# A change to a kernel

A Trainium2 kernel in Tile. Each change is traced through the code before it is run; then its result is given, and at the end why.

## The inputs

From the reference program:

~~~python
D_MODEL = 1024
BATCH = 1
SEQ = 256
DEPTH = 1
RWKV_HEADS = 8
RWKV_HD = 64
RWKV_W = RWKV_HEADS * RWKV_HD
DECAY_LORA = 64
ICLR_LORA = 64
VRES_LORA = 32
GATE_LORA = 128
LNX_EPS = 64e-5
SB_HEADS = 8
SB_HD = 64
SB_W = SB_HEADS * SB_HD
SB_BLOCK = 128
MEM_LEN = 256
MEM_HEADS = 4
MEM_HD = 128
MEM_W = MEM_HEADS * MEM_HD
N_BRANCH = 3
BRANCH_W = 512
D_FF = 2816
CONV_W = 3
NORM_EPS = 1e-6
RWKV_SPLITS = (RWKV_W, RWKV_W, RWKV_W, DECAY_LORA, ICLR_LORA, GATE_LORA)
RWKV_COLS = sum(RWKV_SPLITS)
IN_COLS = RWKV_COLS + 3 * SB_W + MEM_W + N_BRANCH * D_MODEL
DEPTH_2 = 2
N_A = DEPTH_2 // 2
N_B = DEPTH_2 - N_A
M_HEADS = 4
M_DQK = 128
M_DV = D_MODEL // M_HEADS
M_CHUNK = 64
M_SPLITS = [M_HEADS * M_DQK, 2 * M_HEADS * M_DQK, 2 * M_HEADS * M_DQK + M_HEADS * M_DV,
            2 * M_HEADS * M_DQK + 2 * M_HEADS * M_DV, 2 * M_HEADS * M_DQK + 2 * M_HEADS * M_DV + M_HEADS]
M_IN = 2 * M_HEADS * M_DQK + 2 * M_HEADS * M_DV + 2 * M_HEADS
A_HEADS = 8
MOBA_TOPK = 3
def setup_inputs(seed=0):
    out = dict(first_inputs(seed))
    for name, value in second_inputs(seed + 1).items():
        if name != "x":
            out[name + "_2"] = value
    return out
def setup_inputs(seed=0):
    import zlib
    import numpy as np
    out = dict(_drawn_inputs(seed))
    spreads = {}
    factors = {'decay_w2': 6.812,
     'iclr_a0': 4.123,
     'k_k': 4.18,
     'k_a': 2.86,
     'lnx_g': 3.355,
     'lnx_b': 8.0,
     'sb_q_norm_g': 6.12,
     'sb_k_norm_g': 5.764,
     'mem_norm_g': 8.0,
     'mem_q_norm_g': 8.0,
     'mem_k_norm_g': 8.0,
     'conv_b': 3.658,
     'a_h_norm_2': 5.182,
     'kv_norm_2': 8.0,
     'k_norm_2': 8.0,
     'b_norm_2': 8.0,
     'b_q_norm_2': 8.0,
     'f_conv_b_2': 6.134}
    for name, (base, spread) in spreads.items():
        noise = np.random.default_rng([zlib.crc32(name.encode()), seed]).standard_normal(out[name].shape)
        drawn = base * np.exp(spread * noise) if base else spread * noise
        out[name] = __import__('jax').numpy.asarray(drawn.astype(out[name].dtype))
    for name, factor in factors.items():
        out[name] = (out[name] * factor).astype(out[name].dtype)
    return out
~~~

## The kernel

This version passes the check below. Parts that the changes do not touch are left out, as marked.

~~~python
import math
from contextlib import ExitStack
import numpy as np
import concourse.bass as bass
import concourse.tile as tile
from concourse import mybir
F32 = mybir.dt.float32
F32R = mybir.dt.float32r
I32 = mybir.dt.int32
AF = mybir.ActivationFunctionType
OP = mybir.AluOpType
AX = mybir.AxisListType
PSUM = bass.MemoryType.PSUM
T = 256
D = 1024
KD = D // 128
# ... lines 17 to 33 left out
def _up(w, gate_first):
    t = _fp(w).reshape(2, NJ, KD, 128, 128)
    if not gate_first:
        t = t[::-1]
    t = t.transpose(1, 0, 2, 3, 4).reshape(-1, KD, 128, 128)
    return np.concatenate([p.reshape(-1, 128, 128) for p in (t[:HEAD, :6], t[:HEAD, 6:], t[HEAD:])], axis=0)
RWKV_ORDER = [12, 13, 4, 5, 6, 7] + [b + p for p in range(4) for b in (0, 8)]
def weight_tiles(i):
    w_in = i["w_in"][0]
    rw = _fp(w_in[:, :1792]).reshape(14, KD, 128, 128)[RWKV_ORDER].reshape(-1, 128, 128)
    kv = i["w_mem_kv"][0].reshape(KD, 128, 8, 128).transpose(0, 2, 1, 3).reshape(-1, 128, 128)
    out = [kv, rw, _tp(w_in[:, 3328:3840]), _tp(w_in[:, 1792:3328])]
    for n in (2, 1, 0):
        g = _fp(w_in[:, 3840 + n * D:3840 + (n + 1) * D]).reshape(KD, KD, 128, 128)
        b = _fp(i["w_branch"][0, n]).reshape(KD, 4, 128, 128)
        out.append(g[0])
        for m in range(KD):
            out += ([g[m + 1]] if m + 1 < KD else []) + [b[m]]
# ... lines 52 to 68 left out
def vec_list(i):
# ... lines 70 to 80 left out
    return [
        ("norm1_g", _cols(i["norm1_g"])), ("mem_norm_g", _cols(i["mem_norm_g"])),
# ... lines 83 to 99 left out
def const_list():
# ... lines 101 to 108 left out
    out.append(("sbmask", np.where(strict, BIG, -BIG)))
    a = np.arange(64)
    st = (a[:, None] < a[None]).astype(np.float64)
    inc = (a[:, None] <= a[None]).astype(np.float64)
    ev = np.concatenate([st, inc], axis=1)
    od = np.concatenate([inc, st], axis=1)
    out.append(("scmask", np.concatenate([np.tile(ev, (2, 1)), np.tile(od, (2, 1))], axis=1)))
# ... lines 116 to 134 left out
def pack(inputs):
# ... lines 136 to 142 left out
    xT = np.ascontiguousarray(i["x"][0].T.reshape(KD, 128, T).transpose(1, 0, 2))
    memT = np.ascontiguousarray(i["mem"][0].T.reshape(KD, 128, T).transpose(1, 0, 2))
    small = np.concatenate([np.concatenate([i["decay_w2"][0], i["iclr_a2"][0]], axis=0), i["gate_g2"][0]], axis=1)
# ... lines 146 to 149 left out
    cst = np.ascontiguousarray(np.concatenate([v for _, v in early], axis=1))
    cst2 = np.ascontiguousarray(np.concatenate([v for _, v in late], axis=1))
    return dict(xT=xT, memT=memT, small=np.ascontiguousarray(small), vecs=vecs, conv=conv, cst=cst, cst2=cst2, wst=wst)
class Ctx:
    pass
def body(tc, a, out, voff, coff, tap=None, upto=99):
    nc = tc.nc
    es = ExitStack()
    V, A, G, PE = nc.vector, nc.scalar, nc.gpsimd, nc.tensor
    cpool = es.enter_context(tc.tile_pool(name="cpool", bufs=1))
    wpool = es.enter_context(tc.tile_pool(name="wpool", bufs=1))
    xpool = es.enter_context(tc.tile_pool(name="xpool", bufs=1))
    spool = es.enter_context(tc.tile_pool(name="spool", bufs=2))
    dpool = es.enter_context(tc.tile_pool(name="dpool", bufs=1, space=bass.MemoryType.DRAM))
# ... lines 164 to 171 left out
        if tap is not None and name in tap:
            nc.sync.dma_start(tap[name], ap)
    first = {}
    class Stream:
# ... lines 176 to 184 left out
                src = wpool.tile([128, 1024], F32, name="wstg", bufs=3)
                nc.sync.dma_start(src, a["wst"][h])
            hi = wpool.tile([128, 1024], F32R, name="whi", bufs=3)
# ... lines 188 to 195 left out
        def fill(self, h):
            while self.nxt <= h:
                self.load(self.nxt)
                self.nxt += 1
        def take(self, n=1):
            h, o = divmod(self.pos, 8)
            self.fill(h + self.ahead)
# ... lines 203 to 208 left out
    W = Stream()
    class Flow:
        n = 0
        chains = []
        def start(self, gen, gap=0):
            c = [self.n + gap, gen]
            self.chains.append(c)
            return c
# ... lines 217 to 225 left out
                    for c in list(self.chains):
                        if c[0] <= self.n:
                            self.step(c)
        def join(self, c):
            while c in self.chains:
                self.step(c)
    flow = Flow()
    warm = cpool.tile([128, 1], F32, name="warm")
    V.memset(warm, 0.0)
    A.activation(warm, warm, AF.Tanh)
    mix = ExitStack()
    mp = mix.enter_context(tc.tile_pool(name="mix1", bufs=1))
    x0 = mp.tile([128, 8, T], F32, name="x0", tag="uv")
    mst = mp.tile([128, 2048], F32, name="mst", tag="rw_bkt")
    mt = mst.rearrange("p (k t) -> p k t", t=T)
    for h in range(3):
        fw = wpool.tile([128, 1024], F32, name="wstg", bufs=3)
        first[h] = fw
    vecs = cpool.tile(list(a["vecs"].shape), F32, name="vecs")
    cst = cpool.tile(list(a["cst"].shape), F32, name="cst")
    small = cpool.tile([128, 1024], F32, name="small")
    for q in range(4):
        o = slice(q % 2 * 512, q % 2 * 512 + 512)
        nc.sync.dma_start(first[q // 2][:, o], a["wst"][q // 2][:, o])
        nc.sync.dma_start(mt[:, 2 * q:2 * q + 2], a["memT"][:, 2 * q:2 * q + 2])
# ... lines 251 to 263 stand in the diff
    def con(n):
        o, w = coff[n]
        return cst[:, o:o + w]
    ident = con("ident")
    ones = cpool.tile([128, 1], F32, name="ones")
    V.memset(ones, 1.0)
    wz = mp.tile([128, 512], mybir.dt.bfloat16, name="wz", tag="t2", bufs=2)
    G.memset(wz, 0.0)
    def split(h, l, src, scale=None):
        if scale is None:
            A.activation(h, src, AF.Copy)
            V.tensor_tensor(l, src, h.bitcast(F32), op=OP.subtract)
        else:
            A.activation(h, src, AF.Identity, scale=scale, bias=0.0)
            V.scalar_tensor_tensor(l, src, scale, h.bitcast(F32), op0=OP.mult, op1=OP.subtract)
    def x8(name, slot):
        return xpool.tile([128, 2048], F32R, name=name, tag="x8" + slot, bufs=1)
    class Pair:
        def __init__(self, name, slots, mk=x8):
            self.h = mk(name + "h", slots[0])
            self.l = mk(name + "l", slots[1])
            self.H = self.h.rearrange("p (k t) -> p k t", t=T)
            self.L = self.l.rearrange("p (k t) -> p k t", t=T)
    class Half:
        def __init__(self, name, slot):
            t = x8(name, slot)
            v = t.rearrange("p (s k t) -> p s k t", s=2, t=T)
            self.H, self.L = v[:, 0], v[:, 1]
    def mm3(o, X, k, w, start, stop, **kw):
        hi, lo = w
        xh, xl = X.H[:, k], X.L[:, k]
        PE.matmul(o, hi, xh, start=start, stop=False, **kw)
        PE.matmul(o, hi, xl, start=False, stop=False, **kw)
        PE.matmul(o, lo, xh, start=False, stop=stop, **kw)
    def fp_tile(o, X, kn=KD):
        for k in range(kn):
            mm3(o, X, k, W.take(), k == 0, k == kn - 1)
            flow.tick()
    def fp_pairs(X, n, evac, kn=KD, first=0):
        for i in range(first, n, 2):
            ps = ps_acc()
            m = min(2, n - i)
            for j in range(m):
                fp_tile(ps[:, j * T:(j + 1) * T], X, kn)
            evac(i, m, ps.rearrange("p (j t) -> p j t", t=T))
    def tp_groups(X, *groups):
        for k in range(KD):
            for po in groups:
                hi, lo = W.take(4)
                for tt in range(2):
                    s = slice(tt * 128, (tt + 1) * 128)
                    PE.matmul(po[tt], X.H[:, k, s], hi, start=(k == 0), stop=False)
                    PE.matmul(po[tt], X.L[:, k, s], hi, start=False, stop=False)
                    PE.matmul(po[tt], X.H[:, k, s], lo, start=False, stop=(k == KD - 1))
                flow.tick(4)
    def tp_group(X):
        po = [ps_acc(), ps_acc()]
        tp_groups(X, po)
        return po
    def rsqrt(v, n, name, E=V, out=None):
        c = "r" if name[:2] == "rw" else "x"
        w = spool.tile([128, 4 * n], F32, name=name + "w", tag=f"nw{n}{c}")
        y, t, z, p = [w[:, i * n:(i + 1) * n] for i in range(4)]
        c1 = 0.703952253 * 0.375
        E.tensor_scalar(y.bitcast(I32), v.bitcast(I32), -0.5, float(0x5F1FFFF9), op0=OP.mult, op1=OP.add)
        E.tensor_tensor(t, y, y, op=OP.mult)
        E.tensor_tensor(t, t, v, op=OP.mult)
        E.tensor_scalar(t, t, -c1, c1 * 2.38924456, op0=OP.mult, op1=OP.add)
        E.tensor_tensor(z, t, y, op=OP.mult)
        E.tensor_tensor(t, z, z, op=OP.mult)
        y = out if out is not None else y
        if E is G:
            E.tensor_tensor(t, t, v, op=OP.mult)
            E.tensor_scalar(t, t, 64.0 / 9, -5.0 / 3, op0=OP.mult, op1=OP.add)
            E.tensor_tensor(p, t, t, op=OP.mult)
            E.tensor_scalar(p, p, 20.0 / 9, None, op0=OP.add)
            E.tensor_tensor(y, p, z, op=OP.mult)
        else:
            E.scalar_tensor_tensor(t, t, 64.0 / 9, v, op0=OP.mult, op1=OP.mult)
            E.scalar_tensor_tensor(p, t, -10.0 / 3, t, op0=OP.add, op1=OP.mult)
            E.scalar_tensor_tensor(y, p, 5.0, z, op0=OP.add, op1=OP.mult)
        return y
    class Stats:
        def __init__(self, name, E=V):
            self.name, self.E = name, E
            self.acc = None
            self.n = 0
        def add(self, x2):
            sq = spool.tile([128, 2, T], F32, name="st_sq", tag="st_sq", bufs=2)
            A.activation(sq, x2, AF.Square)
            if self.acc is None:
                self.acc = sq
            elif self.n == 1:
                n = spool.tile([128, 2, T], F32, name="st_acc", tag="st_acc", bufs=1)
                self.E.tensor_tensor(n, self.acc, sq, op=OP.add)
                self.acc = n
            else:
                (self.E if self.n < 3 else V).tensor_tensor(self.acc, self.acc, sq, op=OP.add)
            self.n += 1
        def __getattr__(self, n):
            if n in ("rs", "ev"):
                self._rows()
            elif n in ("bc", "bc2"):
                self._spread()
            else:
                raise AttributeError(n)
            return self.__dict__[n]
        def _rows(self):
            nm = self.name
            p = ps_m("st_ps")
            V.tensor_tensor(self.acc[:, 0], self.acc[:, 0], self.acc[:, 1], op=OP.add)
            for tt in range(2):
# ... lines 376 to 382 stand in the diff
            pb = ps_m("st_pb")
            for tt in range(2):
                PE.transpose(pb[:, tt * 128:(tt + 1) * 128], self.rs[:, tt:tt + 1].to_broadcast([128, 128]), ident)
# ... lines 386 to 392 stand in the diff
            sq = mp.tile([128, 512], F32, name="hsq", tag="t2", bufs=2)
            A.activation(sq, po[tt], AF.Square)
            V.tensor_reduce(ss[:, tt * nh:(tt + 1) * nh], sq.rearrange("p (h d) -> p h d", d=w), axis=AX.X, op=OP.add)
        v = spool.tile([128, 2 * nh], F32, name=name + "hv", tag=f"hv{nh}")
# ... lines 397 to 403 stand in the diff
        V.tensor_tensor(qn.rearrange("p (h d) -> p h d", d=w), po[tt].rearrange("p (h d) -> p h d", d=w),
                        rs[:, tt * nh:(tt + 1) * nh].unsqueeze(2).to_broadcast([128, nh, w]), op=OP.mult)
        return qn
    psum_tr = None
    def tok_to_feat(qn, dst, tt, gain):
        p = (psum_tr or ps_m)("tr")
        for j in range(4):
            PE.transpose(p[:, j * 128:(j + 1) * 128], qn[:, j * 128:(j + 1) * 128], ident)
        A.activation(dst[:, :, tt * 128:(tt + 1) * 128], p.rearrange("p (j t) -> p j t", t=128), AF.Identity,
                     scale=gain, bias=0.0)
    s4tag = dict(mkT="s4a", mv="s4b", mqT="s4c", sqT="s4d", skT="s4e", sv="s4b", macc0="s4c", macc1="s4a")
    def s4(name):
# ... lines 416 to 422 stand in the diff
        for tt in range(2):
            tok_to_feat(qn[tt], dst, tt, gain)
    def v_tok(po, st, dst):
        for tt in range(2):
# ... lines 427 to 441 stand in the diff
    for _ in range(10):
        PE.matmul(pw, wz[:, 0:128], wz, start=True, stop=True)
    W.fill(0)
    sm = Stats("sm")
    XM = Pair("xm", "ab")
    for k in range(KD):
        split(XM.H[:, k], XM.L[:, k], mt[:, k], vec("mem_norm_g", k))
        if k % 2:
# ... lines 450 to 464 stand in the diff
    pre = cpool.tile([128, 28], F32, name="pre")
    V.tensor_scalar(pre[:, 0:4], vec("k_k", 0, 4), -1.0, None, op0=OP.mult)
    V.tensor_scalar(pre[:, 4:8], vec("k_a", 0, 4), 0.5, None, op0=OP.mult)
    V.tensor_scalar(pre[:, 8:12], vec("k_a", 0, 4), -0.5, 1.0, op0=OP.mult, op1=OP.add)
    V.tensor_scalar(pre[:, 12:26], vec("mu", 0, 14), -1.0, 1.0, op0=OP.mult, op1=OP.add)
    V.memset(pre[:, 26:27], 0.5)
    V.memset(pre[:, 27:28], C_LD)
    gains = cpool.tile([128, 4], F32, name="gains")
    V.tensor_scalar(gains[:, 0:1], vec("sb_q"), 64 ** -0.5, None, op0=OP.mult)
    V.tensor_scalar(gains[:, 1:2], vec("mem_q"), 128 ** -0.5, None, op0=OP.mult)
    V.tensor_scalar(gains[:, 2:3], vec("qn_tail"), 128 ** -0.5, None, op0=OP.mult)
    lr = mp.tile([128, 2, T], F32, name="lr", tag="s4e")
    G.memset(lr[64:128, 0], 0.0)
    G.memset(lr[0:64, 1], 0.0)
    sgl = mp.tile([128, T], F32, name="sgl")
    def shift(ps2, tiles, dsts):
        n = len(tiles)
        m = mp.tile([128, 2, T + 1], F32, name="rw_m", tag="r2", bufs=4)
        G.memset(m[:, :, 0:1], 0.0)
        for j in range(n):
            A.activation(m[:, j, 1:], ps2[:, j], AF.Identity, scale=vec("mu", tiles[j]), bias=0.0)
            o = 12 + tiles[j]
            V.scalar_tensor_tensor(dsts[j], ps2[:, j], pre[:, o:o + 1], m[:, j, 0:T], op0=OP.mult, op1=OP.add)
    krv = {}
# ... lines 489 to 492 left out
    def rw_evac(i, m, ps2):
# ... lines 494 to 503 left out
        for t_ in tl:
            hf, j = t_ % 4 // 2, t_ // 4 * 2 + t_ % 2
            krv[t_] = krt[hf][:, j]
            ds.append(krv[t_])
        shift(ps2, tl, ds)
    def rw_norms():
        pst = ps_r("rw_pst")
        for p in range(4):
            sx = mp.tile([128, T], F32, name="rw_sq", tag="r2", bufs=4)
            A.activation(sx, krv[4 + p], AF.Square, scale=vec("k_k", p))
            for tt in range(2):
                PE.matmul(pst[:, 4 * p + 2 * tt:4 * p + 2 * tt + 2], sx[:, tt * 128:(tt + 1) * 128], con("bones2"),
                          start=True, stop=True)
        v = spool.tile([128, 16], F32, name="rw_v", bufs=1)
        V.tensor_scalar(v, pst[:, 0:16], 1e-24, None, op0=OP.max)
        return rsqrt(v, 16, "rwk")
    def rw_prep(p, rs, SC, BK, UV, wc):
# ... lines 521 to 524 left out
        at, cum, kk, sx, kp, ld = [f[:, i * T:(i + 1) * T] for i in range(6)]
        wt = f[:, 5 * T:].rearrange("p (c t) -> p c t", t=65)
        pu = ps_r("rw_pu")
        PE.matmul(pu, small[:, cs], lr.rearrange("p a t -> p (a t)"), start=True, stop=True)
        pb = ps_r("rw_pb")
        rx = mp.tile([128, 4, 64], F32, name="rw_rx", tag="r2", bufs=4)
        A.activation(rx, rs[:, 4 * p:4 * p + 4].unsqueeze(2).to_broadcast([128, 4, 64]), AF.Copy)
# ... lines 532 to 535 left out
        A.activation(ld, ld, AF.Identity, scale=C_LD, bias=pre[:, 27:28])
        A.activation(at, pu[:, T:2 * T], AF.Tanh, scale=0.5, bias=half_w0[:, 4 + p:5 + p])
        V.tensor_tensor_scan(cum, con("reset"), ld, 0.0, op0=OP.mult, op1=OP.add)
        G.memset(wt[:, :, 0:1], 1.0)
        A.activation(wt[:, :, 1:], cum.rearrange("p (c t) -> p c t", t=64), AF.Exp)
        iw = cum
        A.activation(iw, cum, AF.Exp, scale=-1.0)
        G.tensor_copy(wc[:, p], wt[:, :, 64])
        V.scalar_tensor_tensor(kk, pk, pre[:, p:p + 1], pb[:, 0:T], op0=OP.mult, op1=OP.mult)
        A.activation(sx, at, AF.Identity, scale=pre[:, 4 + p:5 + p], bias=pre[:, 8 + p:9 + p])
        V.tensor_tensor(kp, sx, pk, op=OP.mult)
        V.scalar_tensor_tensor(sx, pr, vec("r_k", p), kp, op0=OP.mult, op1=OP.mult)
        V.scalar_tensor_tensor(at, at, 1.0, kk, op0=OP.add, op1=OP.mult)
        def ch(x_, par):
            return x_[par * 64:(par + 1) * 64].rearrange("p (c t) -> p c t", t=64)
        for par in range(2):
# ... lines 552 to 557 left out
        yield 16
        PE.matmul(pb[:, T:2 * T], con("bones"), sx, start=True, stop=True)
# ... lines 560 to 564 left out
            PE.transpose(pv4[:, c], kf[:, w - 64:w + 64], ident)
        PE.transpose(pv4[0:64, 0], pv[:, 192:256], ident)
        A.activation(UV[64:128, p, :, 0, :], pv4[64:128, :, 0:64], AF.Copy)
        A.activation(UV[0:64, p, 0:3, 1, :], pv4[0:64, 1:4, 64:128], AF.Copy)
        A.activation(UV[0:64, p, 3, 1, :], pv4[0:64, 0, 64:128], AF.Copy)
        V.tensor_tensor(krt[hf][:, 4 + q], pb[:, T:2 * T], pv, op=OP.mult)
    def rw_scores(p, SC, BK, BA, RB, BKT):
        scm = con("scmask").rearrange("p (a t) -> p a t", t=128)
        both = [f("rw_ps").rearrange("p (c t) -> p c t", t=128) for f in (ps_r, ps_m)]
        for c in range(4):
            for par in range(2):
                s = slice(par * 64, (par + 1) * 64)
                PE.matmul(both[par][:, c], BK[s, p, c], SC[s, p, c, par], start=True, stop=True)
        for par in range(2):
            s = slice(par * 64, (par + 1) * 64)
            o = slice((1 - par) * 64, (2 - par) * 64)
            ps3 = both[par]
            V.tensor_tensor(BA[s, p], ps3[s, :, s], scm[s, par, None, s].to_broadcast([64, 4, 64]), op=OP.mult)
            V.tensor_tensor(RB[s, p], ps3[s, :, o], scm[s, par, None, o].to_broadcast([64, 4, 64]), op=OP.mult)
            V.tensor_tensor(SC[o, p, :, par], ps3[o], scm[o, par, None].to_broadcast([64, 4, 128]), op=OP.mult)
        ps = ps_r("rw_pt")
        for c in range(4):
            PE.transpose(ps[:, c * 128:(c + 1) * 128], BK[:, p, c], ident)
        A.activation(BKT[:, p], ps.rearrange("p (c t) -> p c t", t=128), AF.Copy)
    def run_rwkv():
        SC = mp.tile([128, 4, 4, 2, 128], F32, name="rw_sc")
        bk_ = xpool.tile([128, 2048], F32, name="rw_bk", tag="x8e", bufs=1)
        BK = bk_.rearrange("p (q c t) -> p q c t", q=4, c=4)
        ba_ = mp.tile([128, 1536], F32, name="rw_ba", tag="sbt")
        BA = ba_[:, 0:1024].rearrange("p (q c t) -> p q c t", q=4, c=4)
        RB = mp.tile([128, 4, 4, 64], F32, name="rw_rb")
        UV = mp.tile([128, 4, 4, 2, 64], F32, name="rw_uv", tag="uv")
        BKT = mp.tile([128, 4, 4, 128], F32, name="rw_bkt")
        wc = mp.tile([128, 4, 4], F32, name="rw_wc")
        G.memset(UV, 0.0)
        while em.i < 6:
            yield 1
        yield 12
        rs = rw_norms()
# ... lines 604 to 610 stand in the diff
        X = [krt[h][:, 0:2].rearrange("p a (c t) -> p (a c) t", t=64) for h in range(2)]
        Z = mp.tile([128, 16, 64], F32, name="rw_z")
        for h in range(2):
            G.memset(X[h], 0.0)
        G.memset(Z, 0.0)
        nb = mp.tile([128, 16, 16], F32, name="rw_nb", tag="r2", bufs=4)
        xb = mp.tile([128, 16, 16], F32, name="rw_xb", tag="r2", bufs=4)
        tb = mp.tile([128, 15, 15], F32, name="rw_tb", tag="r2", bufs=4)
        xc = mp.tile([128, 16, 16], F32, name="rw_xc", tag="r2", bufs=4)
        G.memset(xb, 0.0)
        G.memset(xb.rearrange("p i j -> p (i j)")[:, 0:256:17], 1.0)
        BAu = BA.rearrange("p q c t -> p (q c) t")
        dn = dpool.tile([8, 16, 16, 16], F32, name="dn")
        dz = dpool.tile([2, 8, 16, 16, 16], F32, name="dz")
        blk = [(slice(64 * (b // 4) + 16 * (b % 4), 64 * (b // 4) + 16 * (b % 4) + 16),
                slice(16 * (b % 4), 16 * (b % 4) + 16)) for b in range(8)]
        for b, (r, j) in enumerate(blk):
            nc.sync.dma_start(dn[b].rearrange("u i j -> i u j"), BAu[r, :, j])
        nc.sync.dma_start(nb, dn.rearrange("b u i j -> (b u) i j"))
        for t in range(1, 16):
            tv = tb[:, 0:t, 0:t]
            V.tensor_tensor(tv, xb[:, 0:t, 0:t].rearrange("p s j -> p j s"),
# ... lines 633 to 646 stand in the diff
            ps = ps_r(name).rearrange("p (u t) -> p u t", t=64)
            for u in range(8):
                for par in range(2):
                    s = slice(par * 64, (par + 1) * 64)
                    PE.matmul(ps[s, u], l[s, u], r[s, u], start=True, stop=True)
            return ps
        for b in (16, 32):
            mk = con(f"lvl{b}")[:, None, :].to_broadcast([128, 8, 64])
            tms = []
            for h in range(2):
                tm = mp.tile([128, 8, 64], F32, name="rw_tm", tag="r2", bufs=4)
                V.tensor_tensor(tm, mm("rw_lt", Bu[h], X[h]), mk, op=OP.mult)
                tms.append(tm)
            for h in range(2):
                yield 4
                pz = mm("rw_lz", tms[h], Zu[h])
                if b != 32:
                    px = mm("rw_lx", Zu[h], tms[h])
                    V.tensor_tensor(X[h], X[h], px, op=OP.add)
                V.tensor_tensor(Zu[h], Zu[h], pz, op=OP.add)
            yield 4
        Y = krt[0][:, 0:4].rearrange("p c (q v) -> p c q v", v=64)
        Sw = None
        for c in range(4):
            pp = ps_r("rw_pp")
# ... lines 672 to 679 left out
            yield 8
# ... lines 681 to 688 left out
            yield 8
            if c < 3:
# ... lines 691 to 707 left out
                if c < 2:
                    Sw = mp.tile([128, 4, 64], F32, name="rw_sw", bufs=1)
                    wb = wc[:, :, c + 1:c + 2].to_broadcast([128, 4, 64])
                    for par in range(2):
                        s = slice(par * 64, (par + 1) * 64)
                        G.tensor_tensor(Sw[s], UV[s, :, c + 1, par], wb[s], op=OP.mult)
            for q in range(4):
                for par in range(2):
                    s = slice(par * 64, (par + 1) * 64)
                    o = slice((1 - par) * 64, (2 - par) * 64)
                    PE.matmul(pp4[o, q, par], RB[s, q, c], UV[s, q, c, par], start=False, stop=True,
                              skip_group_check=True)
            A.activation(Y[64:128, c], pp4[64:128, :, 0], AF.Copy)
            V.tensor_copy(Y[0:64, c], pp4[0:64, :, 1])
            yield 8
        Yf = Y.rearrange("p c q v -> p (c q) v")
        mean = spool.tile([128, 16], F32, name="rw_mean", bufs=1)
        V.tensor_reduce(mean, Yf, axis=AX.X, op=OP.add)
        V.tensor_scalar(mean, mean, 1.0 / 64, None, op0=OP.mult)
        V.tensor_tensor(Yf, Yf, mean.unsqueeze(2).to_broadcast([128, 16, 64]), op=OP.subtract)
        sqy = krt[1][:, 0:4].rearrange("p a (q v) -> p (a q) v", v=64)
        A.activation(sqy, Yf, AF.Square)
        var = spool.tile([128, 16], F32, name="rw_var", bufs=1)
        V.tensor_reduce(var, sqy, axis=AX.X, op=OP.add)
        V.tensor_scalar(var, var, 1.0 / 64, LNX_EPS, op0=OP.mult, op1=OP.add)
# ... lines 733 to 739 stand in the diff
            pyv = py.rearrange("p (q t) -> p q t", t=T)
            for q in range(2):
                for c in range(4):
                    for par in range(2):
                        s = slice(par * 64, (par + 1) * 64)
                        o = slice((1 - par) * 64, (2 - par) * 64)
                        PE.matmul(pyv[s, q, c * 64:(c + 1) * 64], Y[:, c, 2 * hf + q], ident[:, o], start=True,
                                  stop=True)
            pg = ps_r("rw_pg")
            for q in range(2):
                p = 2 * hf + q
                PE.matmul(pg[:, q * T:(q + 1) * T], small[:, 512 + p * 128:512 + (p + 1) * 128], sgl, start=True,
                          stop=True)
            yo = yo_[:, 2 * hf:2 * hf + 2]
            for q in range(2):
                p = 2 * hf + q
                A.activation(yo[:, q], pyv[:, q], AF.Identity, scale=vec("lnx_g", p), bias=vec("lnx_b", p))
            V.tensor_tensor(yo, yo, krt[hf][:, 4:6], op=OP.add)
            V.tensor_tensor(yo, yo, pg.rearrange("p (q t) -> p q t", t=T), op=OP.mult)
            dbg(f"ya{hf}", yo)
            split(YA.H[:, 2 * hf:2 * hf + 2], YA.L[:, 2 * hf:2 * hf + 2], yo)
            yield 6
    class Emit:
        i = 0
    em = Emit()
    def rw_proj(n):
        for _ in range(0, n, 2):
            ps = ps_acc()
            for j in range(2):
                fp_tile(ps[:, j * T:(j + 1) * T], X1)
# ... lines 770 to 772 left out
    ca = flow.start(run_rwkv())
    rw_proj(14)
    def me_scores(h):
        ps = ps_m("me_s")
        ps2 = ps.rearrange("p (a m) -> p a m", m=T)
        mx = spool.tile([128, 2], F32, name="me_mx")
        sm_ = spool.tile([128, 2], F32, name="me_sm")
        pr_ = mp.tile([128, 2, T], F32, name="me_p", tag="t2", bufs=2)
        for tt in range(2):
            PE.matmul(ps2[:, tt], feat["mqT"][:, h, tt * 128:(tt + 1) * 128], feat["mkT"][:, h], start=True, stop=True)
        V.tensor_reduce(mx, ps2, axis=AX.X, op=OP.max, negate=True)
        for tt in range(2):
            A.activation(pr_[:, tt], ps2[:, tt], AF.Exp, bias=mx[:, tt:tt + 1], accum_out=sm_[:, tt:tt + 1])
        V.reciprocal(sm_, sm_)
        V.tensor_tensor(pr_, pr_, sm_.unsqueeze(2).to_broadcast([128, 2, T]), op=OP.mult)
        return pr_
    def memory(po):
        yield from qk_feat(po, None, 4, gains[:, 1:2], "mqT")
        YM = done["yM"] = Half("yM", "a")
        yield 4
        nxt = me_scores(0)
        for h in range(4):
            yield 8
            pr_ = nxt
            pt = ps_m("me_t")
            pt2 = pt.rearrange("p (m t) -> p m t", t=T)
            for mt_ in range(2):
                for tt in range(2):
                    PE.transpose(pt2[:, mt_, tt * 128:(tt + 1) * 128], pr_[:, tt, mt_ * 128:(mt_ + 1) * 128], ident)
            pT = mp.tile([128, 2, T], F32, name="me_pT", bufs=1)
            A.activation(pT, pt2, AF.Copy)
            if h < 3:
                nxt = me_scores(h + 1)
            yield 4
            po_ = ps_m("me_o")
            for mt_ in range(2):
                PE.matmul(po_[:, :T], mv[:, mt_, h * 128:(h + 1) * 128], pT[:, mt_], start=(mt_ == 0), stop=(mt_ == 1))
            split(YM.H[:, h], YM.L[:, h], po_[:, :T])
            dbg(f"ym{h}", YM.H[:, h].bitcast(F32))
        yield 4
    def sticks():
        YB = done["yB"] = Half("yB", "e")
        ehl = mp.tile([128, 4, 384], F32R, name="sb_e", tag="f1")
# ... lines 816 to 824 stand in the diff
                    s = slice(par * 64, (par + 1) * 64)
# ... lines 826 to 859 stand in the diff
    csk = flow.start(qk_feat(pk, None, 8, vec("sb_k"), "skT"))
    sv = s4("sv").rearrange("p a t -> p (a t)").rearrange("p (a c) -> p a c", c=512)
    v_tok(tp_group(X1), None, sv)
    flow.join(csk)
    cb = flow.start(sticks())
    mh = [s4("macc0"), s4("macc1")]
    macc = [mh[m // 4][:, m % 4] for m in range(KD)]
    XO = Pair("xo", "ae")
    for n, chain, Yn in ((2, cm, "yM"), (1, cb, "yB"), (0, ca, "yA")):
        def gate(m):
            pg = ps_acc()
            fp_tile(pg[:, 0:T], X1)
            g = mp.tile([128, T], F32, name="gt", bufs=2)
            A.activation(g, pg[:, 0:T], AF.Tanh, scale=0.5)
            return pg, g
        nxt = gate(0)
        for m in range(KD):
            pg, g = nxt
            if m + 1 < KD:
                nxt = gate(m + 1)
            flow.join(chain)
            fp_tile(pg[:, T:2 * T], done[Yn], 4)
            if n == 2:
                V.scalar_tensor_tensor(macc[m], g, 1.0, pg[:, T:2 * T], op0=OP.add, op1=OP.mult)
# ... lines 884 to 886 left out
            if n == 0:
                split(XO.H[:, m], XO.L[:, m], macc[m], 0.5)
    def residual(X, gains_next, snext, Xn, kn=KD, two=False):
# ... lines 890 to 893 left out
        def after_tile(m):
            for g_, Xo in zip(gains_next, Xn):
                split(Xo.H[:, m], Xo.L[:, m], xt[:, m], vec(g_, m))
            if snext is not None and m % 2:
                snext.add(xt[:, m - 1:m + 1])
        if two:
            ps = [ps_acc() for _ in range(4)]
            for kh in range(2):
                for m in range(KD):
                    o = ps[m // 2][:, m % 2 * T:(m % 2 + 1) * T]
                    for k in range(4 * kh, 4 * kh + 4):
                        mm3(o, X, k, W.take(), k == 0 and m % 2 == 0, k == kn - 1, skip_group_check=True)
                    if kh == 1 and m % 2 == 1:
                        evac(m - 1, 2, ps[m // 2].rearrange("p (j t) -> p j t", t=T))
        elif isinstance(X, list):
            for m in range(KD):
                ps = ps_acc()
                for k in range(kn):
                    hi, lo = W.take()
                    PE.matmul(ps, hi, X[k].rearrange("p s t -> p (s t)"), start=(k == 0), stop=False,
                              skip_group_check=True)
                    PE.matmul(ps[:, 0:T], lo, X[k][:, 0], start=False, stop=(k == kn - 1), skip_group_check=True)
# ... lines 916 to 918 left out
        else:
            for m in range(KD):
                ps = ps_acc()
                fp_tile(ps[:, :T], X, kn)
                evac(m, 1, ps.rearrange("p (j t) -> p j t", t=T))
    xtile = xpool.tile([128, 2048], F32, name="xt", tag="x8c", bufs=1)
    xt = xtile.rearrange("p (k t) -> p k t", t=T)
    for k in range(0, KD, 2):
        nc.gpsimd.dma_start(xt[:, k:k + 2], a["xT"][:, k:k + 2])
    s2 = Stats("s2", G)
# ... lines 929 to 932 left out
    def ffn(X, st, cname, gains_next, snext, Xn_f):
# ... lines 934 to 942 left out
        for b in range(3):
            u = fp.tile([128, 2, T + 2], F32, name=f"ffu{b}")
            G.memset(u[:, :, 0:2], 0.0)
            ub.append(u)
        def evac(i, m, ps2):
            j = i // 2
            u = ub[j % 3]
            V.tensor_tensor(u[:, :, 2:], ps2, st.bc2, op=OP.mult)
# ... lines 951 to 959 left out
            split(Y[j][:, 0], Y[j][:, 1], th)
        ps = [ps_acc() for _ in range(HEAD // 2)]
        for ks in (range(6), range(6, KD)):
            for i in range(HEAD):
                for k in ks:
                    mm3(ps[i // 2][:, i % 2 * T:(i % 2 + 1) * T], X, k, W.take(), k == 0 and i % 2 == 0, k == KD - 1,
                        skip_group_check=True)
                if ks[-1] == KD - 1 and i % 2:
                    evac(i - 1, 2, ps[i // 2].rearrange("p (j t) -> p j t", t=T))
        fp_pairs(X, 2 * NJ, evac, first=HEAD)
# ... lines 970 to 973 left out
    s3 = Stats("s3", G)
# ... lines 975 to 977 left out
    mp = mix.enter_context(tc.tile_pool(name="mix2", bufs=1))
# ... lines 979 to 984 left out
    V.tensor_tensor(gi, pgt[0:4, :T], s3.bc[0:4], op=OP.mult)
    V.tensor_tensor(gf, pgt[32:36, :T], s3.bc[32:36], op=OP.mult)
    V.tensor_scalar(gi, gi, vec("gate_b", 0)[0:4], None, op0=OP.add)
    V.tensor_scalar(gf, gf, vec("gate_b", 1)[0:4], None, op0=OP.add)
    ge = mp.tile([4, T], F32, name="ml_ge")
    A.activation(ge, gf, AF.Abs)
    A.activation(ge, ge, AF.Exp, scale=-1.0)
    A.activation(ge, ge, AF.Ln, bias=1.0)
    V.scalar_tensor_tensor(gf, gf, 0.0, ge, op0=OP.min, op1=OP.subtract)
    gB = mp.tile([4, T], F32, name="ml_gB")
    V.tensor_tensor_scan(gB, ones_row(tc, mp, V), gf, 0.0, op0=OP.mult, op1=OP.add)
# ... lines 996 to 1001 left out
    A.activation(rows[:, 1], rows[:, 1], AF.Exp)
    V.tensor_scalar(rows[:, 2], gM, -1.0, None, op0=OP.mult)
    gcol = mp.tile([128, 3, 2, 4], F32, name="ml_gcol")
    pc = ps_m("ml_pc")
    pcv = pc[:, 0:24].rearrange("p (r a h) -> p r a h", r=3, h=4)
# ... lines 1007 to 1011 left out
    def qk_evac(nm, c_):
        dst = mp.tile([128, 4, T], F32, name=nm)
        qk[nm] = dst
# ... lines 1015 to 1020 left out
    for h in range(4):
# ... lines 1022 to 1028 left out
        A.activation(dm, dm, AF.Exp)
        dms.append(dm)
    for h in range(4):
        pz = ps_m("ml_s")
        PE.matmul(pz[:, 0:256], qk["ml_k"][:, h, 0:128], qk["ml_q"][:, h], start=True, stop=True)
        PE.matmul(pz[:, 256:384], qk["ml_k"][:, h, 128:256], qk["ml_q"][:, h, 128:256], start=True, stop=True)
        V.tensor_tensor(dms[h], dms[h], pz[:, :384], op=OP.mult)
    vx = mp.tile([128, 2, 4, 257], F32, name="ml_v")
    G.memset(vx[:, :, :, 256:257], 1.0)
    so = mp.tile([128, KD, T], F32, name="ml_so")
# ... lines 1039 to 1043 left out
    V.tensor_scalar(hn_half, vec("h_norm", 0, 8), 0.5, None, op0=OP.mult)
    def gated(h):
# ... lines 1046 to 1052 left out
        for k in (2 * h, 2 * h + 1):
            split(XH.H[:, k], XH.L[:, k], so[:, k], hn_half[:, k:k + 1])
# ... lines 1055 to 1058 left out
    for g in range(2):
        po = tp_group(X3)
        for tt in range(2):
            A.activation(vx[:, tt, 2 * g:2 * g + 2, 0:256], po[tt].rearrange("p (h d) -> p h d", d=256), AF.Identity,
                         scale=s3.rs[:, tt:tt + 1], bias=0.0)
# ... lines 1064 to 1077 left out
        den = spool.tile([128, 2, 2], F32, name="ml_den")
        V.scalar_tensor_tensor(den, hd[:, hs], -1.0, hd[:, hs], op0=OP.mult, op1=OP.max)
        V.tensor_tensor(den, den, gcol[:, 1].rearrange("p a h -> p h a")[:, hs], op=OP.max)
        V.tensor_scalar(den, den, 1e15, None, op0=OP.min)
        V.scalar_tensor_tensor(den, den, EPS, den, op0=OP.mult, op1=OP.mult)
        vv = spool.tile([128, 4], F32, name="ml_vv")
        V.scalar_tensor_tensor(vv, hv[:, hs].rearrange("p h a -> p (h a)"), 1.0 / 256, den.rearrange("p h a -> p (h a)"),
                               op0=OP.mult, op1=OP.add)
        rs = rsqrt(vv, 4, "mlr")
        for i in range(4):
            h, tt = 2 * g + i // 2, i % 2
            A.activation(hnum[:, h, tt], hnum[:, h, tt], AF.Identity, scale=rs[:, i:i + 1], bias=0.0)
    fp_pairs(X3, 8, o_evac)
    s4_ = Stats("s4", G)
# ... lines 1092 to 1095 left out
    s5 = Stats("s5", G)
    XQ, XK = ffn(X4, s4_, "conv1", ["b_norm", "kv_norm"], s5, lambda: [Pair("xq", "de"), Pair("xk", "ab")])
    dbg("b2f", xt)
    mix = ExitStack()
    mp = mix.enter_context(tc.tile_pool(name="mix3", bufs=1))
    mbmask = mp.tile([128, 384], F32, name="mbmask")
    nc.sync.dma_start(mbmask, a["cst2"][:, 384:768])
    rope = con("rope").rearrange("p (a c) -> p a c", a=2)
    def rot_feat(X, rotg, tail, name):
        po = tp_group(X)
        rs = head_rs(po, 4, s5.ev, name)
        dst = mp.tile([128, 4, T], F32, name=name, bufs=2)
        for tt in range(2):
            qn = normed(po, tt, rs, 4, name + "n")
# ... lines 1110 to 1124 left out
    def mb_qk(g):
        qk_[g] = (rot_feat(XQ, vec("qn_rot", 0, 32), gains[:, 2:3], "mb_q"),
                  rot_feat(XK, vec("kn_rot", 0, 32), vec("kn_tail"), "mb_k"))
    def mb_scores(g):
        qT, kT = qk_[g]
        for h in range(4):
# ... lines 1131 to 1135 left out
            mx = spool.tile([128, 2], F32, name="mb_mx")
            V.tensor_reduce(mx[:, 0:1], sc[:, 0:128], axis=AX.X, op=OP.max, negate=True)
            V.tensor_reduce(mx[:, 1:2], sc[:, 128:384], axis=AX.X, op=OP.max, negate=True)
            sm_ = spool.tile([128, 2], F32, name="mb_sm")
            A.activation(sc[:, 0:128], sc[:, 0:128], AF.Exp, bias=mx[:, 0:1], accum_out=sm_[:, 0:1])
            A.activation(sc[:, 128:384], sc[:, 128:384], AF.Exp, bias=mx[:, 1:2], accum_out=sm_[:, 1:2])
# ... lines 1142 to 1150 left out
    def mb_values(g):
        po = tp_group(XK)
        vt = mp.tile([128, 2, 512], F32, name="mb_v", bufs=2)
        for tt in range(2):
            A.activation(vt[:, tt], po[tt], AF.Identity, scale=s5.rs[:, tt:tt + 1], bias=0.0)
        for h in range(4):
            pT = pTs[g, h]
            po_ = ps_r("mb_o")
            hs = slice(h * 128, (h + 1) * 128)
            PE.matmul(po_[:, 0:256], vt[:, 0, hs], pT[:, 0:256], start=True, stop=False, skip_group_check=True)
            PE.matmul(po_[:, 128:256], vt[:, 1, hs], pT[:, 256:384], start=False, stop=True, skip_group_check=True)
            split(XA.H[:, 4 * g + h], XA.L[:, 4 * g + h], po_[:, :T])
# ... lines 1163 to 1168 left out
    s6 = Stats("s6", G)
# ... lines 1170 to 1174 left out
    for k in range(KD):
# ... lines 1176 to 1181 left out
def kernel(**inputs):
# ... lines 1183 to 1195 left out
    o = nc.dram_tensor("out_0_dram", (128, KD, T), F32, kind="ExternalOutput").ap()
# ... lines 1197 to 1201 left out
~~~

## The check

Each version is built for the chip and then run in the instruction-level simulator with its race detector on. The run must end, and the outputs must be finite and agree with the reference within bounds. A version can fail by a data race, a semaphore race, a deadlock, NaN or inf, wrong values, a read of memory that it has not written, or a refusal by the build. The simulator fills memory that was never written with NaN and refuses most reads of bytes that still belong to an earlier tile. Tile gives a tile its slot at its first write; tiles of one tag take their slots in the order in which the code first writes them, while other ready work may be reordered; a deadlock over slots is found when the kernel is built. The race detector takes semaphore waits and drains, with what follows from them, as order. Queue order serves between TensorE's matmuls and transposes, except in the row-tile case below; on another engine it does not order a compute instruction's write after an earlier compute instruction's read, whatever the distance. It also counts as data races, when nothing orders them, two engines on one PSUM bank and 32-partition quadrant, reads included; two matmuls from different row tiles of one tiling mode into one bank and quadrant; and two Pool instructions in which different Q7 cores both read or both write the same 16 partitions, the cores being counted from each operand's start partition. A wait on an engine's compute instruction covers its earlier compute instructions. Most reads of SBUF or PSUM bytes last written under another tensor's name are refused, padding included.

## Change 1, to the kernel above

~~~diff
--- before.py
+++ after.py
@@ -251,13 +251,11 @@
         if q == 0:
             nc.scalar.dma_start(vecs, a["vecs"])
     nc.sync.dma_start(first[2], a["wst"][2])
+    W.fill(3)
     nc.sync.dma_start(x0[:, 0:4], a["xT"][:, 0:4])
-    W.fill(3)
+    W.fill(4)
     nc.sync.dma_start(x0[:, 4:8], a["xT"][:, 4:8])
     nc.sync.dma_start(cst[:, 0:128], a["cst"][:, 0:128])
-    W.fill(4)
-    nc.sync.dma_start(cst[:, 128:], a["cst"][:, 128:])
-    nc.sync.dma_start(small, a["small"])
     def vec(n, k=0, w=1):
         o = voff[n][0] + k
         return vecs[:, o:o + w]
@@ -376,7 +374,7 @@
                 PE.matmul(p[:, tt:tt + 1], self.acc[:, 0, tt * 128:(tt + 1) * 128], ones[:, 0:1], start=True, stop=True)
             self.v = spool.tile([128, 2], F32, name=nm + "_v", tag="st_v", bufs=4)
             V.tensor_scalar(self.v, p[:, 0:2], 1.0 / D, EPS, op0=OP.mult, op1=OP.add)
-            self.rs = rsqrt(self.v, 2, nm, G, spool.tile([128, 2], F32, name=nm + "_rs", tag="st_rs", bufs=4))
+            self.rs = rsqrt(self.v, 2, nm, V if nm == "s1" else G, spool.tile([128, 2], F32, name=nm + "_rs", tag="st_rs", bufs=4))
             self.ev = spool.tile([128, 2], F32, name=nm + "_ev", tag="st_ev", bufs=4)
             V.tensor_scalar(self.ev, self.v, EPS, None, op0=OP.mult)
         def _spread(self):
@@ -386,7 +384,7 @@
             self.bc = spool.tile([128, T], F32, name=self.name + "_bc", tag="st_bc", bufs=2)
             A.activation(self.bc, pb[:, :T], AF.Copy)
             self.bc2 = self.bc[:, None, :].to_broadcast([128, 2, T])
-    def head_rs(po, nh, ev, name):
+    def head_rs(po, nh, ev, name, E=V):
         w = 512 // nh
         ss = spool.tile([128, 2 * nh], F32, name=name + "ss", tag=f"hss{nh}")
         for tt in range(2):
@@ -397,7 +395,7 @@
         for tt in range(2):
             s = slice(tt * nh, (tt + 1) * nh)
             V.tensor_scalar(v[:, s], ss[:, s], 1.0 / w, EPS if ev is None else ev[:, tt:tt + 1], op0=OP.mult, op1=OP.add)
-        return rsqrt(v, 2 * nh, name)
+        return rsqrt(v, 2 * nh, name, E)
     def normed(po, tt, rs, nh, name):
         w = 512 // nh
         qn = mp.tile([128, 512], F32, name=name, tag="qn", bufs=2)
@@ -416,7 +414,7 @@
         return mp.tile([128, 4, T], F32, name=name, tag=s4tag[name])
     feat = {}
     def qk_feat(po, st, nh, gain, name):
-        rs = head_rs(po, nh, st and st.ev, name)
+        rs = head_rs(po, nh, st and st.ev, name, G)
         dst = feat[name] = s4(name)
         qn = [normed(po, tt, rs, nh, name + "n") for tt in range(2)]
         yield 24
@@ -427,15 +425,26 @@
             A.activation(dst[:, tt], po[tt], AF.Identity, scale=st.rs[:, tt:tt + 1] if st else 1.0, bias=0.0)
         return dst
     def x1_chain():
-        yield 28
+        yield 16
+        s1.add(x0[:, 0:2])
+        s1.add(x0[:, 2:4])
+        yield 8
+        s1.add(x0[:, 4:6])
+        s1.add(x0[:, 6:8])
+        yield 4
         sm._rows()
+        yield 12
+        s1._rows()
         yield 8
-        s1._rows()
-        yield 12
         s1._spread()
-        for k in range(KD):
-            V.scalar_tensor_tensor(x0[:, k], x0[:, k], vec("norm1_g", k), s1.bc, op0=OP.mult, op1=OP.mult)
-            split(X1.H[:, k], X1.L[:, k], x0[:, k])
+        with tc.high_priority():
+            for k in range(KD):
+                V.scalar_tensor_tensor(x0[:, k], x0[:, k], vec("norm1_g", k), s1.bc, op0=OP.mult, op1=OP.mult)
+                split(X1.H[:, k], X1.L[:, k], x0[:, k])
+        yield 4
+        nc.sync.dma_start(cst[:, 128:], a["cst"][:, 128:])
+        yield 8
+        nc.sync.dma_start(small, a["small"])
     order = ExitStack()
     order.enter_context(tc.manual_schedule(engines={mybir.EngineType.PE}))
     pw = ps_r("warm_ps")
@@ -450,15 +459,12 @@
             sm.add(mt[:, k - 1:k + 1])
     s1 = Stats("s1")
     X1 = Pair("x1", "cd")
-    for k in range(0, KD, 2):
-        s1.add(x0[:, k:k + 2])
-    x1c = flow.start(x1_chain())
+    flow.start(x1_chain())
     pmk, pmv = [ps_r(), ps_r()], [ps_acc(), ps_acc()]
     tp_groups(XM, pmk, pmv)
     mv = s4("mv").rearrange("p a t -> p (a t)").rearrange("p (a c) -> p a c", c=512)
     v_tok(pmv, sm, mv)
     flow.start(qk_feat(pmk, sm, 4, vec("mem_k"), "mkT"))
-    flow.join(x1c)
     half_w0 = cpool.tile([128, 8], F32, name="half_w0")
     V.tensor_scalar(half_w0, vecs[:, voff["w0"][0]:voff["w0"][0] + 8], 0.5, None, op0=OP.mult)
     C_LD = -0.5 * math.exp(-0.5)
@@ -604,7 +610,7 @@
         for p in range(4):
             while em.i < 8 + 2 * p:
                 yield 1
-            yield 4
+            yield 8
             yield from rw_prep(p, rs, SC, BK, UV, wc)
             yield 8
             rw_scores(p, SC, BK, BA, RB, BKT)
@@ -633,14 +639,14 @@
                             nb[:, 0:t, t][:, None, :].to_broadcast([128, t, t]), op=OP.mult)
             V.tensor_reduce(xb[:, t, 0:t], tv, axis=AX.X, op=OP.add)
         V.tensor_copy(xc, xb.rearrange("p i j -> p j i"))
-        for w, sb in ((1, xc), (0, xb)):
+        for w, sb in ((0, xb), (1, xc)):
             nc.sync.dma_start(dz[w].rearrange("b u i j -> (b u) i j"), sb)
+        for h in range(2):
+            for b, (r, j) in enumerate(blk):
+                nc.sync.dma_start(X[h][r, :, j], dz[0, b, 8 * h:8 * h + 8].rearrange("u i j -> i u j"))
         for b, (r, j) in enumerate(blk):
             nc.sync.dma_start(Z[r, :, j], dz[1, b].rearrange("u i j -> i u j"))
-        for b, (r, j) in enumerate(blk):
-            for h in range(2):
-                nc.sync.dma_start(X[h][r, :, j], dz[0, b, 8 * h:8 * h + 8].rearrange("u i j -> i u j"))
-        yield 64
+        yield 72
         Bu = [BAu[:, 8 * h:8 * h + 8] for h in range(2)]
         Zu = [Z[:, 8 * h:8 * h + 8] for h in range(2)]
         def mm(name, l, r):
@@ -733,7 +739,7 @@
         rs = rsqrt(var, 16, "rwg")
         V.tensor_tensor(Yf, Yf, rs.unsqueeze(2).to_broadcast([128, 16, 64]), op=OP.mult)
         YA = done["yA"] = Half("yA", "b")
-        yield 24
+        yield 32
         yo_ = mp.tile([128, 4, T], F32, name="rw_yo", tag="rw_bkt")
         for hf in range(2):
             py = ps_r("rw_py")
@@ -816,9 +822,12 @@
         eh, el = ehl[:, 0:2], ehl[:, 2:4]
         negtri = mp.tile([128, 128], F32R, name="sb_nt")
         A.activation(negtri, con("negtri"), AF.Copy)
-        for p in range(4):
-            ze = mp.tile([128, 4, 384], F32, name="sb_ze", tag="sbt")
-            z, e = ze[:, 0:2], ze[:, 2:4]
+        flow.join(cm)
+        ze = mp.tile([128, 4, 384], F32, name="sb_ze", tag="sbt")
+        zo = [mp.tile([128, 512], F32, name=f"sb_zo{i}", tag="t2", bufs=2) for i in range(2)]
+        zs = [[ze[:, 0], ze[:, 1]], [t_[:, 0:384] for t_ in zo]]
+        e = ze[:, 2:4]
+        def logits(p):
             pz = [ps_m("sb_z") for _ in range(2)]
             for tt in range(2):
                 for par in range(2):
@@ -826,34 +835,43 @@
                     PE.matmul(pz[par][:, tt * 256:256 + tt * 128], feat["skT"][s, p, tt * 128:(tt + 1) * 128],
                               feat["sqT"][s, p, tt * 128:], start=True, stop=True)
             for par in range(2):
-                V.tensor_tensor(z[:, par], pz[par][:, :384], con("sbmask"), op=OP.min)
-            A.activation(e, z, AF.Abs)
+                z = zs[p % 2][par]
+                V.tensor_tensor(z, pz[par][:, :384], con("sbmask"), op=OP.min)
+                A.activation(e[:, par], z, AF.Abs)
             A.activation(e, e, AF.Exp, scale=-1.0)
             A.activation(e, e, AF.Ln, bias=1.0)
-            V.scalar_tensor_tensor(e, z, 0.0, e, op0=OP.max, op1=OP.add)
+            for par in range(2):
+                V.scalar_tensor_tensor(e[:, par], zs[p % 2][par], 0.0, e[:, par], op0=OP.max, op1=OP.add)
             split(eh, el, e)
-            yield 20
+        logits(0)
+        for p in range(4):
+            yield 16 if p else 20
             for par in range(2):
+                z = zs[p % 2][par]
                 pc = ps_m("sb_c")
                 PE.matmul(pc[:, 0:384], negtri, eh[:, par], start=True, stop=False, skip_group_check=True)
                 PE.matmul(pc[:, 0:384], negtri, el[:, par], start=False, stop=False, skip_group_check=True)
                 for x_ in (eh, el):
                     PE.matmul(pc[:, 128:256], negtri[:, 0:1].to_broadcast([128, 128]), x_[:, par, 256:384], start=False,
                               stop=(x_ is el), skip_group_check=True)
-                V.tensor_tensor(z[:, par], z[:, par], pc[:, :384], op=OP.add)
-            A.activation(z, z, AF.Exp)
-            yield 8
+                V.tensor_tensor(z, z, pc[:, :384], op=OP.add)
+                A.activation(z, z, AF.Exp)
+            yield 4
+            if p < 3:
+                logits(p + 1)
+            yield 4
             po_ = ps_m("sb_o")
             for par in range(2):
                 s = slice(par * 64, (par + 1) * 64)
                 h = 2 * p + par
-                PE.matmul(po_[s, 0:256], sv[:, 0, h * 64:(h + 1) * 64], z[:, par, 0:256], start=True, stop=False,
+                z = zs[p % 2][par]
+                PE.matmul(po_[s, 0:256], sv[:, 0, h * 64:(h + 1) * 64], z[:, 0:256], start=True, stop=False,
                           skip_group_check=True)
-                PE.matmul(po_[s, 128:256], sv[:, 1, h * 64:(h + 1) * 64], z[:, par, 256:384], start=False, stop=True,
+                PE.matmul(po_[s, 128:256], sv[:, 1, h * 64:(h + 1) * 64], z[:, 256:384], start=False, stop=True,
                           skip_group_check=True)
             split(YB.H[:, p], YB.L[:, p], po_[:, :T])
             dbg(f"yb{p}", YB.H[:, p].bitcast(F32))
-            yield 4
+        yield 4
     cm = flow.start(memory(tp_group(X1)))
     flow.start(qk_feat(tp_group(X1), None, 8, gains[:, 0:1], "sqT"))
     pk = tp_group(X1)
~~~

### Trace

1. The diff, hunk by hunk.
- Loads: `W.fill(3)` and `W.fill(4)` move ahead of the two `x0` DMAs. The DMAs of `cst[:, 128:]` and `small` leave the head.
- `_rows`: the rsqrt for s1 goes to V. `head_rs` gains `E`, and `qk_feat` passes G (tags nw8x, nw16x).
- `x1_chain`: new yields, the `s1.add` calls, `high_priority`, and the two moved DMAs.
- The `s1.add` loop and `flow.join(x1c)` are removed.
- `run_rwkv`: `yield 4` becomes 8 per p, the dz/X/Z DMAs are reordered, `yield 64` becomes 72, and later 24 becomes 32.
- `sticks`: `flow.join(cm)`, one `ze` (tag sbt), `zo` (tag t2, both slots), and `logits(p+1)` issued early.

2. Load order. wstg has 3 slots, so half 3 waits for the split of half 0 and half 4 for the split of half 1. Neither split needs `x0`, so `x0[:, 4:8]` is late at most. The body of `load` is partly left out, but the order among the weight halves is unchanged.

3. Is X1 written before its first matmul, now that the join is gone? `tp_groups(XM, pmk, pmv)` makes 8·2 calls of `flow.tick(4)`, 64 ticks. Counted at its slowest, the chain starts at n=4 and resumes at 20, 28, 32, 44, 52, 56 and 64. The X1 splits come at 52, the `cst` DMA at 56 and the `small` DMA at 64. `rw_proj(14)` starts after 64, so X1 is written first in the code.

4. Who reads `cst[:, 128:]` before tick 56? The visible readers are bones2, reset, bones, scmask, lvl, sbmask and negtri, all in chains started later, and rope, in mix3. `ident` lies in the part loaded early, if it is the first 128 columns; the list lines are left out. `small` is first read in `rw_prep`. No visible read comes too early.

5. `Stats` slots. st_acc has one slot. The second `s1.add` still precedes `sm._rows` in the code, as before, and waits for the release of sm's tile. `sm._rows` needs nothing from s1, and its PE work precedes that of s1. No cycle here.

6. rsqrt on V and on G. The V form gives (t−10/3)·t+5; the G form gives (t−5/3)²+20/9, the same polynomial. All operands are SBUF tiles of 128 partitions, so Pool touches no PSUM and the cores keep their own partitions.

7. `flow.join(cm)` inside `sticks`. `cm` stands before `cb` in `chains`, so a copied list has already passed it, and `memory` itself neither ticks nor joins. me_p and hsq are finished by then, so `zo` gets the two t2 slots. This closes.

8. Tag sbt. `ba_ = mp.tile([128, 1536], F32, name="rw_ba", tag="sbt")` and `ze = mp.tile([128, 4, 384], F32, name="sb_ze", tag="sbt")` share one slot, since mix1 has `bufs=1`. `ze` gets it at its first write, in `logits(0)`, after every reader of BA has finished. The last readers of BA are the PE matmuls `mm("rw_lt", Bu[h], X[h])`, for b=16 and b=32. PE is under `manual_schedule`, so its instructions keep code order. Does the first PE instruction that needs `ze` come after those matmuls in the code?

9. Ticks, with 0 at the start of `ca`. `rw_proj(14)` gives 14·8 = 112. Four `tp_group` calls (memory, sqT, pk, sv) give 4·32 = 128. `cb` thus starts at 240 and first steps at 241. There `logits(0)` is traced: its pz matmuls need no `ze`, but the min into `zs[0][par]` does. `yield 20` then leads to 261, where `PE.matmul(pc[:, 0:384], negtri, eh[:, par], ...)` is traced. `eh` comes from `split(eh, el, e)`, and `e` is `ze[:, 2:4]`.

10. The RWKV chain before the change. `em.i` reaches 6 after 48 ticks, seen at 49; `yield 12` gives 61; `em.i` reaches 8 at 64, seen at 65. Each p costs 4+16+8 = 28: 93, 121, 149, 177. `yield 64` gives 241, where the b=16 `rw_lt` stands. Three yields of 4 bring b=32 to 253. That is below 261, so PE had passed its last read of BA before the first `sb_c` matmul. This agrees with that version passing.

11. The chain after the change. Each p costs 8+16+8 = 32: 97, 129, 161, 193. The waits `em.i < 10`, 12 and 14 are met by 112 and add nothing after that. `yield 72` gives 265 for the b=16 `rw_lt`, and b=32 follows at 277. Both are beyond 261.

12. Can anything bring it back? The tick and step bodies are left out. Rounding ticks up to four moves both chains by a few ticks and does not recover the 16 between 277 and 261. A yield hidden in the omitted lines of `rw_prep` would only delay RWKV. The first join in the branch loop, `flow.join(chain)` with `cm`, does not step `ca`. `ca` is joined only in the n=0 round, much later. The ticks to 261 come from gate(0) (8), gate(1) (8), the yM tile (4) and gate(2), so the sb_c matmuls are traced there.

13. The cycle. The PE `sb_c` matmul waits for `eh`; `eh` waits for `e` and the min into `ze`; that first write waits for the sbt slot; the slot waits for `rw_lt` for b=16 and b=32; those stand behind `sb_c` in PE order. Letting DVE and ACT run other ready work does not help, because PE's order is fixed.

14. The rest. The dz order is swapped consistently: w=0 is xb, read into X; w=1 is xc, read into Z. `logits(p+1)` writes the other z buffers and rewrites `e` and `eh` after the sb_c reads, which Tile orders. Left out: the ps_m slot count, not needed here.

15. Ranking. The only fault found is the slot cycle on sbt, fixed by the trace order and therefore met on every schedule when slots are allocated at build. The remaining doubt lies in the unseen tick body. The forecast is a deadlock found by the build.

Verdict before the run: it deadlocks (chance of passing: 8 in 100).

### Result

The version deadlocked.

~~~text
DeadlockException: Deadlock detected!
Tile xt_3687 (needed by I-3688, InstDMACopy from kernel.py::945) is waiting for a slot of tag 'x8c' of pool 'xpool' (bufs=1); all of that tag's slots are held by x1h_200.
Tile sb_ze_1915 (needed by I-1924, InstTensorTensor from kernel.py::839) is waiting for a slot of tag 'sbt' of pool 'mix1' (bufs=1); all of that tag's slots are held by rw_ba_521.
Tile wstg_2415 (needed by I-2416, InstDMACopy from kernel.py::186) is waiting for a slot of tag 'wstg' (without tag= or offset=, a tile's tag is its name) of pool 'wpool' (bufs=3); all of that tag's slots are held by wstg_2158, wstg_2264, wstg_2346.
Tile whi_2160 (needed by I-2162, InstActivation from kernel.py::192) is waiting for a slot of tag 'whi' (without tag= or offset=, a tile's tag is its name) of pool 'wpool' (bufs=3); all of that tag's slots are held by whi_1951, whi_1983, whi_2029.
If the tiles on a line above must be live at the same time, raise bufs= for their tag or give some of them another tag.
  line 1215, in kernel: with _tile.TileContext(nc, schedule_with_timeline_sim=True) as tc:
~~~

## Trying a fix

Step 13 found this cycle: `sb_ze_1915` waits on `sbt`, held by `rw_ba_521`; the `xt_3687`, `wstg_2415` and `whi_2160` lines are work behind it. A repair must trace `ze` after BA's last matmul; a flag does so whatever the yield counts, and needs no space.

~~~diff
--- before.py
+++ after.py
@@ -664,4 +664,5 @@
                 V.tensor_tensor(tm, mm("rw_lt", Bu[h], X[h]), mk, op=OP.mult)
                 tms.append(tm)
+            em.lt = b
             for h in range(2):
                 yield 4
@@ -768,4 +769,5 @@
     class Emit:
         i = 0
+        lt = 0
     em = Emit()
     def rw_proj(n):
@@ -824,4 +826,6 @@
         A.activation(negtri, con("negtri"), AF.Copy)
         flow.join(cm)
+        while em.lt < 32:
+            yield 1
         ze = mp.tile([128, 4, 384], F32, name="sb_ze", tag="sbt")
         zo = [mp.tile([128, 512], F32, name=f"sb_zo{i}", tag="t2", bufs=2) for i in range(2)]
~~~

Both `rw_lt` groups now precede every `sticks` matmul in PE order, so BA can release its slot before `ze` is needed. By step 11's count the flag is set near 277. The join of `cb` near 352 steps only `cb`, so a flag later than that would loop forever; 75 ticks of margin make this unlikely. The longer run of `sticks` under that join, and races hidden by the deadlock, remain the risk. Chance of passing: 77 in 100.

The patched version passed the check.

The run confirms that `rw_lt` before `sticks` on PE removes the deadlock, though the patched version was not run on a chip. The flag cures the fault but holds all of `logits(0)` back to about 277: its `pz` matmuls need no `ze`, yet now wait too. A repair need not trace `ze` after BA's last matmul, as the try put it: before the change `ze` was first written at 241 and the b=32 `rw_lt` came at 253, and that version passed. Only the PE instructions that depend on `ze` must come after. By that count the wait could stand after `logits(0)`, which was not run; a tag of its own for `rw_ba` would cost space. The doubt about an endless join rested on the left-out step body; the patched build ended, so no such loop occurred. The flag still does not serve whatever the yield counts: by the printed `join`, it has to be set before `cb` is joined.

## Why change 1 failed

The deciding rule is that of Tile's slots: a one-slot tag passes on only after the earlier tile's last reader, and a deadlock over it, by the check's account, is found at build. With PE in code order under `manual_schedule`, that reader has to stand before any PE instruction that depends on the later tile. Before the change the tag was shared too; the shorter yields alone kept that order.

On a chip. The build stops while the instructions are being ordered, so no program exists and nothing reaches a chip.

The trace in hindsight. The forecast was right, and steps 8 to 13 decided it; their recount holds by the printed yields.

A false step. Step 7: "`cm` stands before `cb` in `chains`". Memory starts at 144, first steps at 145, and its yields (24, 4, four times 12, 4) end it at 225, so by the printed yields it has left the list before 240. The step's conclusion stands.

Left-out lines: the body of tick and step (9 to 12), possible yields and BA readers in the omitted parts of the RWKV chain (8, 10 to 12), the place where `order` is closed (8, 13), and the column of `ident` (4, a guess).

The doubts of steps 2 to 6 did not stop the patched version, which keeps those lines and passed.

To carry over. When yields are retimed between two chains whose tiles share the one slot of a tag, recount which chain's PE instructions come first in the code: with PE held in code order, every PE instruction that the release of the earlier tile's slot waits for, directly or through other engines, must precede the first PE instruction that depends on the later tile.
